# A change to a kernel

A Trainium2 kernel in raw Bass. Each change is traced through the code before it is run; then its result is given, and at the end why.

## The inputs

From the reference program:

~~~python
D_MODEL = 1024
BATCH = 1
SEQ = 1024
DEPTH = 1
N_BRANCH = 4
BW = 256
EPS = 1e-6
RWKV_HEADS = 4
RWKV_HEAD = BW // RWKV_HEADS
RWKV_DECAY_LORA = 64
RWKV_A_LORA = 64
RWKV_SHIFT_WIDTH = 3 * BW + RWKV_DECAY_LORA + RWKV_A_LORA
RWKV_LN_EPS = 64e-5
HGRN_HEADS = 4
HGRN_EXPAND = BW // HGRN_HEADS
HGRN_VHEAD = BW // HGRN_HEADS
HGRN_CHUNK = 64
RET_HEADS = 4
RET_VHEAD = BW // RET_HEADS
RET_QKHEAD = RET_VHEAD // 2
RET_QK = RET_HEADS * RET_QKHEAD
RET_CHUNK = 128
ROPE_BASE = 10000.0
LRU_BLOCKS = 4
LRU_BLOCK = BW // LRU_BLOCKS
CONV_WIDTH = 4
LRU_C = 8.0
IN_SPLITS = (
    BW, BW, BW, RWKV_DECAY_LORA, RWKV_A_LORA, BW,
    BW, BW, BW, BW,
    RET_QK, RET_QK, BW, BW,
    BW, BW,
    N_BRANCH * D_MODEL,
)
IN_WIDTH = sum(IN_SPLITS)
kernel_name = "hybrid_rwkv7_hgrn2_retnet_rglru_trunk"
~~~

The reference program's inputs, by name, type and shape:

~~~text
x: float32 [1, 1024, 1024]
c: float32 [1, 1024]
norm_g: float32 [1, 1024]
w_mod: float32 [1, 1024, 3072]
b_mod: float32 [1, 3072]
w_in: float32 [1, 1024, 7552]
rwkv_mu: float32 [1, 896]
rwkv_w0: float32 [1, 256]
rwkv_w2: float32 [1, 64, 256]
rwkv_a0: float32 [1, 256]
rwkv_a2: float32 [1, 64, 256]
rwkv_kk: float32 [1, 256]
rwkv_ka: float32 [1, 256]
rwkv_rk: float32 [1, 256]
rwkv_ln_g: float32 [1, 256]
rwkv_ln_b: float32 [1, 256]
hgrn_lb: float32 [1, 256]
hgrn_norm_g: float32 [1, 256]
ret_norm_g: float32 [1, 256]
lru_conv_w: float32 [1, 4, 256]
lru_conv_b: float32 [1, 256]
lru_wa: float32 [1, 4, 64, 64]
lru_ba: float32 [1, 256]
lru_wx: float32 [1, 4, 64, 64]
lru_bx: float32 [1, 256]
lru_lam: float32 [1, 256]
w_branch: float32 [1, 4, 256, 1024]
w_out: float32 [1, 1024, 1024]
final_g: float32 [1024]
~~~

## The kernel

This version passes the check below. Parts that the changes do not touch are left out, as marked.

~~~python
from contextlib import ExitStack
import numpy as np
import concourse.bass as bass
from concourse import mybir
F32 = mybir.dt.float32
F32R = mybir.dt.float32r
ACT = mybir.ActivationFunctionType
ALU = mybir.AluOpType
P = 128
T = 1024
D = 1024
BW = 256
KT = D // P
HALF = 512
NT = T // P
C = 64
RET_SCALE = 32 ** -0.5
EPS = 1e-6
RWKV_LN_EPS = 64e-5
LEVELS = (64, 32, 16, 8, 4, 2, 1)
NLOW = 6
AR, AK, AV, AWA, AG = 0, 2, 4, 6, 7
BQ, BF, BI, BG = 9, 11, 13, 15
CQ, CK, CV, CG = 17, 18, 19, 21
DX, DG = 23, 25
MG = 27
PARAMS = (("c", 8), ("norm_g", 8), ("b_mod", 16), ("mu", 7), ("w0", 2), ("a0", 2), ("kk", 2), ("ka", 2),
          ("rk", 2), ("ln_g", 2), ("ln_b", 2), ("lb", 2), ("hgrn_g", 2), ("ret_g", 2), ("conv_w", 8),
          ("conv_b", 2), ("ba", 2), ("bx", 2), ("lam", 2), ("eps", 1), ("ln_eps", 1), ("gamma_c", 1))
TABLES = (("ident", 128), ("blockones", 128), ("perm", 128), ("xi", 128), ("zeta", 128), ("decay", 512),
          ("low", NLOW * 32), ("m_rwkv", 128), ("lev", 6 * 64), ("up1", 64), ("eye64", 64), ("ret_head", 4))
def columns(fields):
    at, n = {}, 0
    for name, k in fields:
        at[name] = (n, n + k)
        n += k
    return at, n
PCOL, NPAR = columns(PARAMS)
TCOL, NTAB = columns(TABLES)
PROJ = {DX: 0, DX + 1: 1, DG: 2, DG + 1: 3, AR: 8, AR + 1: 9, AK: 10, AK + 1: 11, AV: 12, AV + 1: 13, AWA: 16,
        CQ: 20, CK: 21, CG: 6, CG + 1: 7, CV: 6, CV + 1: 7, BI: 10, BI + 1: 11, BQ: 0, BQ + 1: 1, AG: 2, AG + 1: 3,
        BG: 10, BG + 1: 11}
TIME_MAJOR = {CV: (22, 0), CV + 1: (22, 1), BI: (8, 0), BI + 1: (8, 1)}
GATED = (DG, DG + 1, CG, CG + 1, AG, AG + 1, BG, BG + 1)
BULK_D = [DX, DX + 1, DG, DG + 1]
BULK_A = [AR, AR + 1, AK, AK + 1, AV, AV + 1, AWA]
BULK_C = [CQ, CK, CV, CV + 1, CG, CG + 1]
BULK_B = [BF, BF + 1, AG, AG + 1, BI, BI + 1, BQ, BQ + 1, BG, BG + 1]
MERGE_BRANCHES = (3, 2, 0, 1)
MERGE_TILES = [(b, m) for b in MERGE_BRANCHES for m in (4, 5, 6, 7, 2, 3, 0, 1)]
BULK = (BULK_D + BULK_A + BULK_C + [MG + 8 * b + m for b, m in MERGE_TILES[:16]] + BULK_B
        + [MG + 8 * b + m for b, m in MERGE_TILES[16:]])
BULK_AT = {ct: n for n, ct in enumerate(BULK)}
Y_SLOT = {3: 2, 2: 6, 0: 2, 1: 10}
MERGED = 16
def build(nc, ins, out_d):
    x_d, w_mod_d, w_in_d, w_branch_d, w_out_d = (ins[n] for n in ("x", "w_mod", "w_in", "w_branch", "w_out"))
    with ExitStack() as ctx:
        def sb(name, shape, dt=F32):
            return ctx.enter_context(nc.sbuf_tensor(name, shape, dt))
        def sem(name):
            return ctx.enter_context(nc.semaphore(name))
        counts = {}
        def after(s):
            counts[s.name] = counts.get(s.name, 0) + 1
            return counts[s.name]
# ... lines 67 to 143 left out
        s_b_z_ready = sem("b_z_ready")
        s_b_o_ready = sem("b_o_ready")
        s_b_s_ready = sem("b_s_ready")
        s_b_p_ready = sem("b_p_ready")
        s_b_scores_done = sem("b_scores_done")
        s_b_o_done = sem("b_o_done")
        s_b_ke_ready = sem("b_ke_ready")
        s_b_snew_done = sem("b_snew_done")
# ... lines 152 to 184 left out
        s_b_d_ready = sem("b_d_ready")
        s_b_e_ready = sem("b_e_ready")
# ... lines 187 to 196 left out
        s_vector_step = sem("vector_step")
# ... lines 198 to 209 left out
        slots = sb("slots", [P, 24, T])
# ... lines 211 to 216 left out
        small = sb("small", [P, 80])
        bank = [ctx.enter_context(nc.psum_tensor(f"bank{i}", [P, HALF], F32)) for i in range(8)]
        def slot(i):
            return slots[:, i, :]
        def pair(i):
            return slots[:, i:i + 2, :]
        def pc(name, j=0):
            a = PCOL[name][0] + j
            return par[:, a:a + 1]
        def pcs(name):
            a, b = PCOL[name]
            return par[:, a:b]
        def tb(name):
            a, b = TCOL[name]
            return tab[:, a:b]
        def st(a, n):
            return stage[:, a:a + n]
# ... lines 234 to 236 left out
        sc1, sc2, sc3, sc4 = (small[:, a:a + 2] for a in (46, 48, 50, 52))
        ssq2, rs2 = small[:, 54:62], small[:, 62:70]
        ones = small[:, 70:71]
        e_last = small[:, 72:74]
        acc = slots[:, 0:2, :].rearrange("p a t -> p (a t)")
        w_mod = [slots[:, 2 + 2 * i:4 + 2 * i, :].rearrange("p a t -> p (a t)") for i in range(4)]
        hn_f32 = [st(HALF * i, HALF) for i in range(4)]
# ... lines 244 to 261 left out
        def m13(h):
            return m_all[:, h % 2, 0, h // 2, :]
        def m24(h):
            return m_all[:, h % 2, 1, h // 2, :]
        xx = st(3844, 512).rearrange("p (a h t) -> p a h t", a=2, h=4)
        G = st(4356, 128)
        v_lev = b_hat.rearrange("p g t -> p (g t)").rearrange("p (h t) -> p h t", h=4)
        w_t = k_hat.rearrange("p g t -> p (g t)")
        p_sb = b_end.rearrange("p g t -> p (g t)")
        u_sb = k_end.rearrange("p g t -> p (g t)")
        sig = [st(4484 + 512 * n, 512) for n in range(2)]
        dz = st(0, 9 * 256).rearrange("p (l j t) -> p l j t", l=9, j=2)
        ke_tm = st(2304, 256)
        h_diag = st(2560, 128).rearrange("p (h t) -> p h t", h=4)
        h_p = st(2688, 512).rearrange("p (h t) -> p h t", h=4)
        h_prod = st(3200, 384).rearrange("p (j l t) -> p j l t", j=2, l=NLOW)
        h_s = st(3584, 128)
        h_qe = st(3712, 256).rearrange("p (j t) -> p j t", j=2)
        b_f = [st(T * j, T) for j in range(2)]
        b_f_raw = [st(2304 + T * j, T) for j in range(2)]
        b_reset = st(4352, T)
        OUT_W = (12, 13, 14, 15, 8, 9, 0, 1)
        def over(name, at, dt=F32):
            return nc.alloc_sbuf_tensor_at(name, [P, T], dt, offset=at)[:, :]
        row = 4 * T
# ... lines 287 to 339 left out
            def split_out_w(k):
                pool.wait_ge(s_x_landed[k], 32)
                if k < 4:
                    pool.wait_ge(s_y_ready[1], 4)
                else:
                    pool.wait_ge(s_gate_acc, 8)
                nc.gpsimd.tensor_copy(out_w_hi[k], out_w_raw[k]).then_inc(s_pool_step, 1)
                pool.wait_ge(s_pool_step, after(s_pool_step))
                nc.gpsimd.tensor_tensor(out_w_lo[k], out_w_raw[k], out_w_hi[k].bitcast(F32), ALU.subtract).then_inc(s_out_w_ready, 1)
# ... lines 349 to 379 left out
        def _(pe):
# ... lines 381 to 396 left out
            def turn_tile(ct):
                bi = BULK_AT[ct]
                for n in range(2):
                    pe.wait_ge(s_evac, 2 * bi + n + 1)
                    for i4 in range(4):
                        last = pe.transpose(bank[(0 if bi % 2 == 0 else 2) + n][:, i4 * P:(i4 + 1) * P],
                                            slot(PROJ[ct])[:, n * HALF + i4 * P:n * HALF + (i4 + 1) * P], ident)
                    last.then_inc(s_tm_turned, 1)
                state["turned"] += 1
# ... lines 406 to 429 left out
            def project_part(part):
                bi = state["bi"]
                if part == 0:
                    pe.wait_ge(s_evac, 2 * bi - 2)
                    if BULK[bi - 2] in TIME_MAJOR:
                        pe.wait_ge(s_tm_ready, 4)
                stream(bi, BULK[bi], (0, 1) if bi % 2 == 0 else (2, 3), (part,))
            def fill(count):
                for _ in range(count):
                    merge_piece(state["piece"] % 10)
                    state["piece"] += 1
# ... lines 441 to 511 left out
            def head_sums(src, turn):
                for j in range(2):
                    pe.wait_ge(s_squares, 2 * turn + j + 1)
                    for n in range(2):
                        mm(bank[4 + 2 * j + n][:, :], blockones,
                           slot(src + j)[:, n * HALF:(n + 1) * HALF], start=True, stop=True).then_inc(s_head_sums, 1)
# ... lines 518 to 539 left out
            def ret_scores(i):
                pe.wait_ge(s_ret_q_ready, i + 1)
                if i >= 2:
                    pe.wait_ge(s_ret_p_ready, i - 1)
                mm(bank[5 + i % 2][:, :], slot(21)[:, i * P:(i + 1) * P], ret_q[i % 2], start=True, stop=True).then_inc(s_ret_s_done, 1)
# ... lines 545 to 568 left out
            def turn(o, src):
                return pe.transpose(o, src, ident)
# ... lines 571 to 602 left out
            def each(f):
                for h in range(4):
                    for c in range(2):
                        last = f(h, slice(64 * c, 64 * c + 64), c)
                return last
# ... lines 608 to 691 left out
            for i in range(NT):
                ts = slice(i * P, (i + 1) * P)
                pe.wait_ge(s_b_z_ready, i + 1)
                if i:
                    pe.wait_ge(s_b_o_ready, i)
                    pe.wait_ge(s_b_s_ready, 2 * i + 1)
                    pe.wait_ge(s_b_p_ready, i)
                turn(bank[6][:, 0:128], dz[:, 8, 0, :])
                turn(bank[6][:, 128:256], dz[:, 8, 1, :])
                halves = [slice(64 * hh, 64 * hh + 64) for hh in range(2)]
                for j in range(2):
                    for hh, r in enumerate(halves):
                        mm(bank[4 + hh][0:64, 384 + j * 64:448 + j * 64], dz[r, 0, j, 0:64], dz[r, 0, j, 64:128],
                           start=True, stop=True)
                for j in range(2):
                    for nb in (0, 2):
                        for hh, r in enumerate(halves):
                            mm(bank[6 + hh][32 * nb:32 * nb + 32, 256 + j * 32:288 + j * 32],
                               dz[r, 1, j, 32 * nb:32 * nb + 32], dz[r, 1, j, 32 * nb + 32:32 * nb + 64],
                               start=True, stop=True, tile_position=(64 * hh, 32 * nb))
                for j in range(2):
                    for l in range(NLOW):
                        for nb in range(4):
                            for hh, r in enumerate(halves):
                                if l < 5:
                                    z = dz[r, 2 + l, j, 32 * nb:32 * nb + 32]
                                    lhs, rhs = z, z
                                else:
                                    cs = slice(i * P + 32 * nb, i * P + 32 * nb + 32)
                                    lhs, rhs = slot(12 + j)[r, cs], slot(0 + j)[r, cs]
                                c0 = j * 192 + l * 32
                                last = mm(bank[4 + hh][32 * nb:32 * nb + 32, c0:c0 + 32], lhs, rhs, start=True,
                                          stop=True, tile_position=(64 * hh, 32 * nb))
                last.then_inc(s_b_scores_done, 2)
                fill(3)
                pe.wait_ge(s_b_p_ready, i + 1)
                pe.wait_ge(s_b_s_ready, 2 * i + 1)
                for h in range(4):
                    j, r = h // 2, slice(64 * (h % 2), 64 * (h % 2) + 64)
                    mm(bank[7][r, j * P:(j + 1) * P], h_s[r, j * 64:j * 64 + 64], h_qe[r, j, :], start=(j == 0),
                       stop=False, skip_group_check=True)
                for h in range(4):
                    j, r = h // 2, slice(64 * (h % 2), 64 * (h % 2) + 64)
                    last = mm(bank[7][r, j * P:(j + 1) * P], v_b[:, i, 64 * h:64 * h + 64], h_p[:, h, :],
                              start=False, stop=True, skip_group_check=True)
                last.then_inc(s_b_o_done, 1)
                pe.wait_ge(s_b_ke_ready, i + 1)
                for h in range(4):
                    j, r = h // 2, slice(64 * (h % 2), 64 * (h % 2) + 64)
                    hc = slice(64 * h, 64 * h + 64)
                    last = mm(bank[6][r, 384 + j * 64:448 + j * 64], ke_tm[:, hc], v_b[:, i, hc], start=True, stop=True)
                last.then_inc(s_b_snew_done, 1)
                fill(7 if i + 1 < NT else 4)
            pe.wait_ge(s_b_s_ready, 17)
            for n in range(2):
                for j in range(2):
# ... lines 748 to 773 left out
        def _(act):
            act.dma_start(ident, ins["tables"][:, 0:P]).then_inc(s_ident_landed, 16)
            def halves(n):
                return slice(n * HALF, (n + 1) * HALF)
            act.wait_ge(s_params_landed, 16)
            nc.scalar.activation(cond, pcs("c"), ACT.Silu).then_inc(s_cond_ready, 1)
            act.wait_ge(s_cond_ready, after(s_cond_ready))
            def squares_of_x(n):
                for i in range(4 * n, 4 * n + 4):
                    act.wait_ge(s_x_landed[i], 16)
                    nc.scalar.activation(scratch, slot(MERGED + i), ACT.Square, accum_out=ssq[:, i:i + 1])\
                        .then_inc(s_x_squares, 1)
                    act.wait_ge(s_x_squares, after(s_x_squares))
                half = slice(4 * n, 4 * n + 4)
                nc.scalar.activation(rs[:, half], ssq[:, half], ACT.Sqrt, scale=1.0 / D, bias=pc("eps"))\
                    .then_inc(s_x_rms, 1)
                act.wait_ge(s_x_rms, after(s_x_rms))
            def normalise_x(n):
                act.wait_ge(s_rs_ready, n + 1)
                for i in range(4 * n, 4 * n + 4):
                    nc.scalar.activation(slot(MERGED + i), slot(MERGED + i), ACT.Copy, scale=rs[:, i:i + 1])\
                        .then_inc(s_xn_ready, 1)
                    act.wait_ge(s_xn_ready, after(s_xn_ready))
# ... lines 797 to 800 left out
            for u in range(16):
                n, k = u // 8, u % 8
                act.wait_ge(s_hn_f32_ready, u + 1)
                nc.scalar.activation(hn_hi[:, k, halves(n)], hn_f32[u % 4], ACT.Copy).then_inc(s_hn_hi_ready, 1)
                act.wait_ge(s_hn_hi_ready, after(s_hn_hi_ready))
            act.wait_ge(s_lam_abs, 1)
            nc.scalar.activation(sc2, sc1, ACT.Exp, scale=-1.0).then_inc(s_lam_exp, 1)
            act.wait_ge(s_lam_exp, after(s_lam_exp))
            act.wait_ge(s_lb_shifted, 1)
            nc.scalar.activation(lball, sc4, ACT.Exp).then_inc(s_lb_exp, 1)
            act.wait_ge(s_lb_exp, after(s_lb_exp))
            state = {"bi": 0, "merge": 0}
            def evac(count):
                for _ in range(count):
                    bi = state["bi"]
                    ct = BULK[bi]
                    banks = (0, 1) if bi % 2 == 0 else (2, 3)
                    for n in range(2):
                        act.wait_ge(s_proj_done, 2 * bi + n + 1)
                        src = bank[banks[n]][:, :]
                        if ct in (BF, BF + 1):
                            nc.scalar.activation(b_f_raw[ct - BF][:, halves(n)], src, ACT.Copy).then_inc(s_evac, 1)
                            act.wait_ge(s_evac, after(s_evac))
                        else:
                            nc.scalar.activation(slot(PROJ[ct])[:, halves(n)], src,
                                                 ACT.Silu if ct in GATED else ACT.Copy).then_inc(s_evac, 1)
                            act.wait_ge(s_evac, after(s_evac))
                    state["bi"] += 1
            def evac_turned(ct, turned):
                bi = BULK_AT[ct]
                s0, j = TIME_MAJOR[ct]
                dst = pair(s0).rearrange("p a t -> p (a t)").rearrange("p (i c) -> p i c", i=NT)
                for n in range(2):
                    act.wait_ge(s_tm_turned, 2 * turned + n + 1)
                    nc.scalar.activation(dst[:, 4 * n:4 * n + 4, j * P:(j + 1) * P],
                                         bank[(0 if bi % 2 == 0 else 2) + n][:, :].rearrange("p (i c) -> p i c", c=P),
                                         ACT.Copy).then_inc(s_tm_ready, 1)
                    act.wait_ge(s_tm_ready, after(s_tm_ready))
            def merge_gate():
                bi, mi = state["bi"], state["merge"]
                for n in range(2):
                    act.wait_ge(s_proj_done, 2 * bi + n + 1)
                    if mi:
                        act.wait_ge(s_merged, 2 * (mi - 1) + n + 1)
                    nc.scalar.activation(sig[n], bank[n][:, :], ACT.Sigmoid).then_inc(s_evac, 1)
                    act.wait_ge(s_evac, after(s_evac))
                state["bi"] += 1
                state["merge"] += 1
# ... lines 849 to 913 left out
            def squares(src, tmp):
                for j in range(2):
                    nc.scalar.activation(slot(tmp + j), slot(src + j), ACT.Square).then_inc(s_squares, 1)
                    act.wait_ge(s_squares, after(s_squares))
            def roots(tmp, turn, scale, eps):
                for j in range(2):
                    act.wait_ge(s_head_sums, 4 * turn + 2 * j + 2)
                    for n in range(2):
                        nc.scalar.activation(slot(tmp + j)[:, halves(n)], bank[4 + 2 * j + n][:, :],
                                             ACT.Sqrt, scale=scale, bias=pc(eps)).then_inc(s_roots, 1)
                        act.wait_ge(s_roots, after(s_roots))
            def decays(i):
# ... lines 926 to 942 left out
            for i in range(NT):
                act.wait_ge(s_a_tm1_done, i + 1)
                nc.scalar.activation(tm1, bank[4][:, :], ACT.Copy).then_inc(s_a_tm_ready, 1)
                act.wait_ge(s_a_tm_ready, after(s_a_tm_ready))
                act.wait_ge(s_a_tm2_done, i + 1)
                nc.scalar.activation(tm2, bank[5][:, :], ACT.Copy).then_inc(s_a_tm_ready, 1)
                act.wait_ge(s_a_tm_ready, after(s_a_tm_ready))
                merge_gate()
                act.wait_ge(s_a_p_done, i + 1)
                nc.scalar.activation(p_sb, bank[4][:, 0:256], ACT.Copy).then_inc(s_a_p_ready, 1)
                act.wait_ge(s_a_p_ready, after(s_a_p_ready))
                act.wait_ge(s_a_w_done, i + 1)
# ... lines 955 to 958 left out
                act.wait_ge(s_a_u_done, i + 1)
                nc.scalar.activation(u_sb, bank[5][:, 0:256], ACT.Copy).then_inc(s_a_u_ready, 1)
                act.wait_ge(s_a_u_ready, after(s_a_u_ready))
                for c in range(2):
# ... lines 963 to 986 left out
            evac(1)
            roots(6, 2, 1.0 / 64, "ln_eps")
            act.wait_ge(s_b_d_ready, 1)
            nc.scalar.activation(dz[:, :, :, :], dz[:, :, :, :], ACT.Exp).then_inc(s_b_e_ready, 1)
            act.wait_ge(s_b_e_ready, after(s_b_e_ready))
            evac(1)
            act.wait_ge(s_a_bonus_done, 4)
# ... lines 994 to 998 left out
                nc.scalar.activation(slot(12 + j), b_f_raw[j], ACT.Sigmoid, scale=-1.0).then_inc(s_b_k_sig, 1)
                act.wait_ge(s_b_k_sig, after(s_b_k_sig))
            evac(2)
            for i in range(NT):
                act.wait_ge(s_b_scores_done, 2 * i + 1)
                nc.scalar.activation(ke_tm, bank[6][:, 0:256], ACT.Copy).then_inc(s_b_ke_ready, 1)
                act.wait_ge(s_b_ke_ready, after(s_b_ke_ready))
                act.wait_ge(s_b_o_done, i + 1)
                nc.scalar.activation(pair(6)[:, :, i * P:(i + 1) * P],
                                     bank[7][:, 0:256].rearrange("p (j t) -> p j t", j=2), ACT.Copy)\
                    .then_inc(s_b_o_ready, 1)
                act.wait_ge(s_b_o_ready, after(s_b_o_ready))
                if i + 1 < NT:
                    act.wait_ge(s_b_d_ready, i + 2)
                    nc.scalar.activation(dz[:, :, :, :], dz[:, :, :, :], ACT.Exp).then_inc(s_b_e_ready, 1)
                    act.wait_ge(s_b_e_ready, after(s_b_e_ready))
                    merge_gate()
            for n in range(2):
                for j in range(2):
                    nc.scalar.activation(slot(12 + j)[:, halves(n)], slot(6 + j)[:, halves(n)], ACT.Square)\
                        .then_inc(s_squares, 1)
                    act.wait_ge(s_squares, after(s_squares))
            for n in range(2):
                for j in range(2):
                    act.wait_ge(s_head_sums, 12 + 2 * n + j + 1)
                    nc.scalar.activation(slot(12 + j)[:, halves(n)], bank[4 + 2 * j + n][:, :], ACT.Sqrt,
                                         scale=1.0 / 64, bias=pc("eps")).then_inc(s_roots, 1)
                    act.wait_ge(s_roots, after(s_roots))
            merge_gate()
# ... lines 1028 to 1040 left out
            def split_merged(tt):
                if tt >= 2:
                    act.wait_ge(s_out_done, 2 * (tt - 1))
                nc.scalar.activation(merged_hi[tt % 2].rearrange("p (k t) -> p k t", t=P),
                                     slots[:, MERGED:MERGED + KT, tt * P:(tt + 1) * P], ACT.Copy)\
                    .then_inc(s_merged_hi_ready, 1)
                act.wait_ge(s_merged_hi_ready, after(s_merged_hi_ready))
# ... lines 1048 to 1071 left out
        def _(dve):
            def halves(n):
                return slice(n * HALF, (n + 1) * HALF)
            MUL, ADD, SUB, MAX = ALU.mult, ALU.add, ALU.subtract, ALU.max
# ... lines 1076 to 1259 left out
            def by_chunk(ap):
                return ap.rearrange("p (i t) -> p i t", t=P)
            def over_chunks(name):
                return tb(name).unsqueeze(1).to_broadcast([P, NT, P])
# ... lines 1264 to 1272 left out
            def ret_mask_q(i):
                q_all = slot(20)[:, i * P:(i + 1) * P].unsqueeze(1).to_broadcast([P, 4, P])
                if i >= 2:
                    dve.wait_ge(s_ret_s_done, i - 1)
                nc.vector.tensor_tensor(ret_q[i % 2], q_all, heads.to_broadcast([P, 4, P]), MUL)\
                    .then_inc(s_ret_q_ready, 1)
                dve.wait_ge(s_ret_q_ready, after(s_ret_q_ready))
# ... lines 1280 to 1303 left out
            def normed(o, tmp, turn, gain, g, final):
                for j in range(2):
                    dve.wait_ge(s_roots, 4 * turn + 2 * j + 2)
                    nc.vector.reciprocal(slot(tmp + j), slot(tmp + j)).then_inc(s_vector_step, 1)
                    dve.wait_ge(s_vector_step, after(s_vector_step))
                    nc.vector.tensor_tensor(slot(o + j), slot(o + j), slot(tmp + j), MUL).then_inc(s_vector_step, 1)
                    dve.wait_ge(s_vector_step, after(s_vector_step))
                    nc.vector.scalar_tensor_tensor(out=slot(g + j), in0=slot(o + j), scalar=pc(gain, j),
                                                   in1=slot(g + j), op0=MUL, op1=MUL).then_inc(final, 1)
                    dve.wait_ge(final, after(final))
# ... lines 1314 to 1316 left out
            def merge():
                mi = state["merge"]
                b, m = MERGE_TILES[mi]
                bi = BULK_AT[MG + 8 * b + m]
                for n in range(2):
                    dve.wait_ge(s_evac, 2 * bi + n + 1)
                    dve.wait_ge(s_br_done, 2 * mi + n + 1)
                    o = slot(MERGED + m)[:, halves(n)]
                    if mi == 4 and n == 0:
                        dve.wait_ge(s_y_ready[2], 2)
                    if mi < 8:
                        nc.vector.tensor_tensor(o, sig[n], bank[2 + n][:, :], MUL).then_inc(s_merged, 1)
                        dve.wait_ge(s_merged, after(s_merged))
                    else:
                        nc.vector.tensor_tensor(sig[n], sig[n], bank[2 + n][:, :], MUL).then_inc(s_vector_step, 1)
                        dve.wait_ge(s_vector_step, after(s_vector_step))
                        nc.vector.tensor_tensor(o, o, sig[n], ADD).then_inc(s_merged, 1)
                        dve.wait_ge(s_merged, after(s_merged))
                state["merge"] += 1
# ... lines 1336 to 1339 left out
                def four(s):
                    return pair(s)[:, :, tsl].rearrange("p j (c t) -> p j c t", t=C)
                def jc(ap):
                    return ap.rearrange("p (j c) t -> p j c t", c=2)
# ... lines 1344 to 1370 left out
                def heads_of(a, par):
                    return xx[:, a, :, :].rearrange("p (j o) t -> p j o t", o=2)[:, :, par, :]
# ... lines 1373 to 1380 left out
                def lev(l):
                    return tb("lev")[:, l * C:(l + 1) * C].unsqueeze(1).to_broadcast([P, 4, C])
# ... lines 1383 to 1458 left out
                nc.vector.tensor_tensor_scan(slot(14 + j), b_reset, b_f[j], 0.0, MUL, ADD).then_inc(s_b_scanned, 1)
                dve.wait_ge(s_b_scanned, after(s_b_scanned))
            def exponents(i):
                b = pair(14)[:, :, i * P:(i + 1) * P]
                for li, hl in enumerate(LEVELS):
                    nb = 64 // hl
                    bb = b.rearrange("p j (n s) -> p j n s", s=2 * hl)
                    zz = dz[:, li, :, :].rearrange("p j (n s) -> p j n s", s=2 * hl)
                    mid = bb[:, :, :, hl - 1:hl].to_broadcast([P, 2, nb, hl])
                    nc.vector.tensor_tensor(zz[:, :, :, 0:hl], mid, bb[:, :, :, 0:hl], SUB).then_inc(s_vector_step, 1)
                    dve.wait_ge(s_vector_step, after(s_vector_step))
                    nc.vector.tensor_tensor(zz[:, :, :, hl:2 * hl], bb[:, :, :, hl:2 * hl], mid, SUB)\
                        .then_inc(s_vector_step, 1)
                    dve.wait_ge(s_vector_step, after(s_vector_step))
                nc.vector.tensor_copy(dz[:, 7, :, :], b).then_inc(s_vector_step, 1)
                dve.wait_ge(s_vector_step, after(s_vector_step))
                nc.vector.tensor_tensor(dz[:, 8, :, :], b[:, :, P - 1:P].to_broadcast([P, 2, P]), b, SUB)\
                    .then_inc(s_b_d_ready, 1)
                dve.wait_ge(s_b_d_ready, after(s_b_d_ready))
            exponents(0)
            for j in range(2):
# ... lines 1480 to 1484 left out
                dve.wait_ge(s_vector_step, after(s_vector_step))
                nc.vector.tensor_scalar(y, y, pc("ln_g", j), pc("ln_b", j), MUL, ADD).then_inc(s_vector_step, 1)
                dve.wait_ge(s_vector_step, after(s_vector_step))
                for n in range(2):
# ... lines 1489 to 1497 left out
            for j in range(2):
# ... lines 1499 to 1501 left out
                dve.wait_ge(s_vector_step, after(s_vector_step))
            nc.vector.memset(h_p, 0.0).then_inc(s_vector_step, 1)
            dve.wait_ge(s_vector_step, after(s_vector_step))
            nc.vector.memset(h_s, 0.0).then_inc(s_b_s_ready, 1)
            dve.wait_ge(s_b_s_ready, after(s_b_s_ready))
            def decayed(i):
                tsl = slice(i * P, (i + 1) * P)
                dve.wait_ge(s_b_e_ready, i + 1)
                q, k = pair(0)[:, :, tsl], pair(12)[:, :, tsl]
                for li, hl in enumerate(LEVELS):
                    zz = dz[:, li, :, :].rearrange("p j (n s) -> p j n s", s=2 * hl)
                    kk = k.rearrange("p j (n s) -> p j n s", s=2 * hl)
                    qq = q.rearrange("p j (n s) -> p j n s", s=2 * hl)
                    nc.vector.tensor_tensor(zz[:, :, :, 0:hl], zz[:, :, :, 0:hl], kk[:, :, :, 0:hl], MUL)\
                        .then_inc(s_vector_step, 1)
                    dve.wait_ge(s_vector_step, after(s_vector_step))
                    nc.vector.tensor_tensor(zz[:, :, :, hl:2 * hl], zz[:, :, :, hl:2 * hl],
                                            qq[:, :, :, hl:2 * hl], MUL).then_inc(s_vector_step, 1)
                    dve.wait_ge(s_vector_step, after(s_vector_step))
                nc.vector.tensor_copy(e_last, dz[:, 7, :, P - 1:P].rearrange("p j t -> p (j t)"))\
                    .then_inc(s_vector_step, 1)
                dve.wait_ge(s_vector_step, after(s_vector_step))
                nc.vector.tensor_tensor(h_qe, dz[:, 7, :, :], q, MUL).then_inc(s_vector_step, 1)
                dve.wait_ge(s_vector_step, after(s_vector_step))
                nc.vector.tensor_tensor(dz[:, 8, :, :], dz[:, 8, :, :], k, MUL).then_inc(s_b_z_ready, 1)
                dve.wait_ge(s_b_z_ready, after(s_b_z_ready))
            decayed(0)
            for i in range(NT):
                low = tb("low").rearrange("p (l t) -> p l t", l=NLOW)
                hd4 = h_diag.rearrange("p (j o) t -> p j o t", o=2)
                hp4 = h_p.rearrange("p (j o) t -> p j o t", o=2)
                for hh in range(2):
                    dve.wait_ge(s_b_scores_done, 2 * i + hh + 1)
                    for j in range(2):
                        nc.vector.tensor_tensor(h_prod[:, j],
                                                bank[4 + hh][:, j * 192:(j + 1) * 192].rearrange( "p (l t) -> p l t", l=NLOW),
                                                low, MUL).then_inc(s_vector_step, 1)
                        dve.wait_ge(s_vector_step, after(s_vector_step))
                    nc.vector.tensor_reduce(hd4[:, :, hh, :], h_prod.rearrange("p j l t -> p j t l"),
                                            mybir.AxisListType.X, ADD).then_inc(s_vector_step, 1)
                    dve.wait_ge(s_vector_step, after(s_vector_step))
                    nc.vector.tensor_copy(hp4[0:64, :, hh, 64:128],
                                          bank[4 + hh][0:64, 384:512].rearrange("p (j t) -> p j t", j=2))\
                        .then_inc(s_vector_step, 1)
                    dve.wait_ge(s_vector_step, after(s_vector_step))
                    dve.wait_ge(s_b_ke_ready, i + 1)
                    for nb in (0, 2):
                        r = slice(32 * nb, 32 * nb + 32)
                        nc.vector.tensor_copy(hp4[r, :, hh, 32 * nb + 32:32 * nb + 64],
                                              bank[6 + hh][r, 256:320].rearrange("p (j t) -> p j t", j=2))\
                            .then_inc(s_vector_step, 1)
                        dve.wait_ge(s_vector_step, after(s_vector_step))
                for nb in range(4):
                    r = slice(32 * nb, 32 * nb + 32)
                    nc.vector.tensor_copy(h_p[r, :, 32 * nb:32 * nb + 32], h_diag[r, :, :])\
                        .then_inc(s_vector_step if nb < 3 else s_b_p_ready, 1)
                    dve.wait_ge(s_vector_step if nb < 3 else s_b_p_ready, after(s_vector_step if nb < 3 else s_b_p_ready))
                if i + 1 < NT:
                    exponents(i + 1)
                dve.wait_ge(s_b_snew_done, i + 1)
                for j in range(2):
                    nc.vector.scalar_tensor_tensor(out=h_s[:, j * 64:(j + 1) * 64],
                                                   in0=h_s[:, j * 64:(j + 1) * 64],
                                                   scalar=e_last[:, j:j + 1],
                                                   in1=bank[6][:, 384 + j * 64:448 + j * 64], op0=MUL,
                                                   op1=ADD).then_inc(s_b_s_ready, 1)
                    dve.wait_ge(s_b_s_ready, after(s_b_s_ready))
                if i + 1 < NT:
                    decayed(i + 1)
                    merge()
            dve.wait_ge(s_b_o_ready, NT)
            for j in range(2):
                nc.vector.scalar_tensor_tensor(out=slot(10 + j), in0=slot(6 + j), scalar=pc("hgrn_g", j),
                                               in1=slot(10 + j), op0=MUL, op1=MUL).then_inc(s_vector_step, 1)
                dve.wait_ge(s_vector_step, after(s_vector_step))
            for n in range(2):
# ... lines 1578 to 1607 left out
            def split_merged(tt):
                dve.wait_ge(s_merged_hi_ready, tt + 1)
                tt_hi = merged_hi[tt % 2].rearrange("p (k t) -> p k t", t=P)
                nc.vector.tensor_tensor(merged_lo[tt % 2].rearrange("p (k t) -> p k t", t=P),
                                        slots[:, MERGED:MERGED + KT, tt * P:(tt + 1) * P],
                                        tt_hi.bitcast(F32), SUB).then_inc(s_merged_lo_ready, 1)
                dve.wait_ge(s_merged_lo_ready, after(s_merged_lo_ready))
            split_merged(0)
# ... lines 1616 to 1636 left out
TAB_DMAS = 48
# ... lines 1638 to 1659 left out
    low = [(ks // (2 * l) == qs // (2 * l)) & (ks % (2 * l) < l) & (qs % (2 * l) >= l) for l in LEVELS[2:]]
# ... lines 1661 to 1674 left out
def kernel(**inputs):
# ... lines 1676 to 1679 left out
    def cols(v):
        return v.reshape(-1, P).T
# ... lines 1682 to 1699 left out
    ins = {n[3:]: nc.dram_tensor(n, v.shape, F32, kind="ExternalInput").ap() for n, v in arrays.items()}
    out = nc.dram_tensor("out", (1, T, D), F32, kind="ExternalOutput").ap()
# ... lines 1702 to 1705 left out
~~~

## The check

Each version is built for the chip and then run in the instruction-level simulator with its race detector on. The run must end, and the outputs must be finite and agree with the reference within bounds. A version can fail by a data race, a semaphore race, a deadlock, NaN or inf, wrong values, a read of memory that it has not written, or a refusal by the build. The simulator fills memory that was never written with NaN and refuses most reads of bytes that still belong to an earlier tile. The race detector takes semaphore waits and drains, with what follows from them, as order. Queue order serves between TensorE's matmuls and transposes, except in the row-tile case below; on another engine it does not order a compute instruction's write after an earlier compute instruction's read, whatever the distance. It also counts as data races, when nothing orders them, two engines on one PSUM bank and 32-partition quadrant, reads included; two matmuls from different row tiles of one tiling mode into one bank and quadrant; and two Pool instructions in which different Q7 cores both read or both write the same 16 partitions, the cores being counted from each operand's start partition. A wait on an engine's compute instruction covers its earlier compute instructions. Most reads of SBUF or PSUM bytes last written under another tensor's name are refused, padding included.

## Change 1, to the kernel above

~~~diff
--- before.py
+++ after.py
@@ -145,6 +145,7 @@
         s_b_o_ready = sem("b_o_ready")
         s_b_s_ready = sem("b_s_ready")
         s_b_p_ready = sem("b_p_ready")
+        s_b_diag_ready = sem("b_diag_ready")
         s_b_scores_done = sem("b_scores_done")
         s_b_o_done = sem("b_o_done")
         s_b_ke_ready = sem("b_ke_ready")
@@ -237,7 +238,7 @@
         sc1, sc2, sc3, sc4 = (small[:, a:a + 2] for a in (46, 48, 50, 52))
         ssq2, rs2 = small[:, 54:62], small[:, 62:70]
         ones = small[:, 70:71]
-        e_last = small[:, 72:74]
+        e_last = [small[:, 72 + 2 * i:74 + 2 * i] for i in range(2)]
         acc = slots[:, 0:2, :].rearrange("p a t -> p (a t)")
         w_mod = [slots[:, 2 + 2 * i:4 + 2 * i, :].rearrange("p a t -> p (a t)") for i in range(4)]
         hn_f32 = [st(HALF * i, HALF) for i in range(4)]
@@ -270,13 +271,14 @@
         p_sb = b_end.rearrange("p g t -> p (g t)")
         u_sb = k_end.rearrange("p g t -> p (g t)")
         sig = [st(4484 + 512 * n, 512) for n in range(2)]
-        dz = st(0, 9 * 256).rearrange("p (l j t) -> p l j t", l=9, j=2)
+        dz = [buf.rearrange("p (l j t) -> p l j t", l=9, j=2)
+              for buf in (st(0, 9 * 256), slots[:, 4:7, :].rearrange("p a t -> p (a t)")[:, 0:9 * 256])]
         ke_tm = st(2304, 256)
         h_diag = st(2560, 128).rearrange("p (h t) -> p h t", h=4)
         h_p = st(2688, 512).rearrange("p (h t) -> p h t", h=4)
         h_prod = st(3200, 384).rearrange("p (j l t) -> p j l t", j=2, l=NLOW)
         h_s = st(3584, 128)
-        h_qe = st(3712, 256).rearrange("p (j t) -> p j t", j=2)
+        h_qe = [st(3712 + 256 * i, 256).rearrange("p (j t) -> p j t", j=2) for i in range(2)]
         b_f = [st(T * j, T) for j in range(2)]
         b_f_raw = [st(2304 + T * j, T) for j in range(2)]
         b_reset = st(4352, T)
@@ -695,26 +697,30 @@
                 if i:
                     pe.wait_ge(s_b_o_ready, i)
                     pe.wait_ge(s_b_s_ready, 2 * i + 1)
-                    pe.wait_ge(s_b_p_ready, i)
-                turn(bank[6][:, 0:128], dz[:, 8, 0, :])
-                turn(bank[6][:, 128:256], dz[:, 8, 1, :])
+                    pe.wait_ge(s_b_p_ready, 7 * i)
+                zd = dz[i % 2]
+                turn(bank[6][:, 0:128], zd[:, 8, 0, :])
+                turn(bank[6][:, 128:256], zd[:, 8, 1, :])
                 halves = [slice(64 * hh, 64 * hh + 64) for hh in range(2)]
                 for j in range(2):
                     for hh, r in enumerate(halves):
-                        mm(bank[4 + hh][0:64, 384 + j * 64:448 + j * 64], dz[r, 0, j, 0:64], dz[r, 0, j, 64:128],
-                           start=True, stop=True)
+                        c0 = 256 + hh * 128 + j * 64
+                        mm(bank[7][0:64, c0:c0 + 64], zd[r, 0, j, 0:64], zd[r, 0, j, 64:128], start=True, stop=True)
                 for j in range(2):
                     for nb in (0, 2):
                         for hh, r in enumerate(halves):
-                            mm(bank[6 + hh][32 * nb:32 * nb + 32, 256 + j * 32:288 + j * 32],
-                               dz[r, 1, j, 32 * nb:32 * nb + 32], dz[r, 1, j, 32 * nb + 32:32 * nb + 64],
-                               start=True, stop=True, tile_position=(64 * hh, 32 * nb))
+                            c0 = 256 + hh * 64 + j * 32
+                            mm(bank[6][32 * nb:32 * nb + 32, c0:c0 + 32], zd[r, 1, j, 32 * nb:32 * nb + 32],
+                               zd[r, 1, j, 32 * nb + 32:32 * nb + 64], start=True, stop=True,
+                               tile_position=(64 * hh, 32 * nb))
                 for j in range(2):
+                    if j == 1:
+                        fill(1)
                     for l in range(NLOW):
                         for nb in range(4):
                             for hh, r in enumerate(halves):
                                 if l < 5:
-                                    z = dz[r, 2 + l, j, 32 * nb:32 * nb + 32]
+                                    z = zd[r, 2 + l, j, 32 * nb:32 * nb + 32]
                                     lhs, rhs = z, z
                                 else:
                                     cs = slice(i * P + 32 * nb, i * P + 32 * nb + 32)
@@ -722,13 +728,13 @@
                                 c0 = j * 192 + l * 32
                                 last = mm(bank[4 + hh][32 * nb:32 * nb + 32, c0:c0 + 32], lhs, rhs, start=True,
                                           stop=True, tile_position=(64 * hh, 32 * nb))
-                last.then_inc(s_b_scores_done, 2)
-                fill(3)
-                pe.wait_ge(s_b_p_ready, i + 1)
+                last.then_inc(s_b_scores_done, 1)
+                fill(4)
+                pe.wait_ge(s_b_p_ready, 7 * i + 7)
                 pe.wait_ge(s_b_s_ready, 2 * i + 1)
                 for h in range(4):
                     j, r = h // 2, slice(64 * (h % 2), 64 * (h % 2) + 64)
-                    mm(bank[7][r, j * P:(j + 1) * P], h_s[r, j * 64:j * 64 + 64], h_qe[r, j, :], start=(j == 0),
+                    mm(bank[7][r, j * P:(j + 1) * P], h_s[r, j * 64:j * 64 + 64], h_qe[i % 2][r, j, :], start=(j == 0),
                        stop=False, skip_group_check=True)
                 for h in range(4):
                     j, r = h // 2, slice(64 * (h % 2), 64 * (h % 2) + 64)
@@ -741,7 +747,7 @@
                     hc = slice(64 * h, 64 * h + 64)
                     last = mm(bank[6][r, 384 + j * 64:448 + j * 64], ke_tm[:, hc], v_b[:, i, hc], start=True, stop=True)
                 last.then_inc(s_b_snew_done, 1)
-                fill(7 if i + 1 < NT else 4)
+                fill(5 if i + 1 < NT else 2)
             pe.wait_ge(s_b_s_ready, 17)
             for n in range(2):
                 for j in range(2):
@@ -987,7 +993,7 @@
             evac(1)
             roots(6, 2, 1.0 / 64, "ln_eps")
             act.wait_ge(s_b_d_ready, 1)
-            nc.scalar.activation(dz[:, :, :, :], dz[:, :, :, :], ACT.Exp).then_inc(s_b_e_ready, 1)
+            nc.scalar.activation(dz[0][:, :, :, :], dz[0][:, :, :, :], ACT.Exp).then_inc(s_b_e_ready, 1)
             act.wait_ge(s_b_e_ready, after(s_b_e_ready))
             evac(1)
             act.wait_ge(s_a_bonus_done, 4)
@@ -999,23 +1005,42 @@
                 nc.scalar.activation(slot(12 + j), b_f_raw[j], ACT.Sigmoid, scale=-1.0).then_inc(s_b_k_sig, 1)
                 act.wait_ge(s_b_k_sig, after(s_b_k_sig))
             evac(2)
+            hp4 = h_p.rearrange("p (j o) t -> p o j t", o=2)
             for i in range(NT):
-                act.wait_ge(s_b_scores_done, 2 * i + 1)
+                if i + 1 < NT:
+                    act.wait_ge(s_b_d_ready, i + 2)
+                    zd = dz[(i + 1) % 2]
+                    nc.scalar.activation(zd[:, :, :, :], zd[:, :, :, :], ACT.Exp).then_inc(s_b_e_ready, 1)
+                    act.wait_ge(s_b_e_ready, after(s_b_e_ready))
+                act.wait_ge(s_b_scores_done, i + 1)
                 nc.scalar.activation(ke_tm, bank[6][:, 0:256], ACT.Copy).then_inc(s_b_ke_ready, 1)
                 act.wait_ge(s_b_ke_ready, after(s_b_ke_ready))
+                nc.scalar.activation(hp4[0:64, :, :, 64:128],
+                                     bank[7][0:64, 256:512].rearrange("p (o j t) -> p o j t", o=2, j=2), ACT.Copy)\
+                    .then_inc(s_b_p_ready, 1)
+                act.wait_ge(s_b_p_ready, after(s_b_p_ready))
+                for nb in (0, 2):
+                    r = slice(32 * nb, 32 * nb + 32)
+                    nc.scalar.activation(hp4[r, :, :, 32 * nb + 32:32 * nb + 64],
+                                         bank[6][r, 256:384].rearrange("p (o j t) -> p o j t", o=2, j=2), ACT.Copy)\
+                        .then_inc(s_b_p_ready, 1)
+                    act.wait_ge(s_b_p_ready, after(s_b_p_ready))
+                act.wait_ge(s_b_diag_ready, 2 * i + 2)
+                for nb in range(4):
+                    r = slice(32 * nb, 32 * nb + 32)
+                    nc.scalar.activation(h_p[r, :, 32 * nb:32 * nb + 32], h_diag[r, :, :], ACT.Copy)\
+                        .then_inc(s_b_p_ready, 1)
+                    act.wait_ge(s_b_p_ready, after(s_b_p_ready))
                 act.wait_ge(s_b_o_done, i + 1)
-                nc.scalar.activation(pair(6)[:, :, i * P:(i + 1) * P],
+                nc.scalar.activation(pair(14)[:, :, i * P:(i + 1) * P],
                                      bank[7][:, 0:256].rearrange("p (j t) -> p j t", j=2), ACT.Copy)\
                     .then_inc(s_b_o_ready, 1)
                 act.wait_ge(s_b_o_ready, after(s_b_o_ready))
                 if i + 1 < NT:
-                    act.wait_ge(s_b_d_ready, i + 2)
-                    nc.scalar.activation(dz[:, :, :, :], dz[:, :, :, :], ACT.Exp).then_inc(s_b_e_ready, 1)
-                    act.wait_ge(s_b_e_ready, after(s_b_e_ready))
                     merge_gate()
             for n in range(2):
                 for j in range(2):
-                    nc.scalar.activation(slot(12 + j)[:, halves(n)], slot(6 + j)[:, halves(n)], ACT.Square)\
+                    nc.scalar.activation(slot(12 + j)[:, halves(n)], slot(14 + j)[:, halves(n)], ACT.Square)\
                         .then_inc(s_squares, 1)
                     act.wait_ge(s_squares, after(s_squares))
             for n in range(2):
@@ -1459,20 +1484,20 @@
                 nc.vector.tensor_tensor_scan(slot(14 + j), b_reset, b_f[j], 0.0, MUL, ADD).then_inc(s_b_scanned, 1)
                 dve.wait_ge(s_b_scanned, after(s_b_scanned))
             def exponents(i):
-                b = pair(14)[:, :, i * P:(i + 1) * P]
+                b, zd = pair(14)[:, :, i * P:(i + 1) * P], dz[i % 2]
                 for li, hl in enumerate(LEVELS):
                     nb = 64 // hl
                     bb = b.rearrange("p j (n s) -> p j n s", s=2 * hl)
-                    zz = dz[:, li, :, :].rearrange("p j (n s) -> p j n s", s=2 * hl)
+                    zz = zd[:, li, :, :].rearrange("p j (n s) -> p j n s", s=2 * hl)
                     mid = bb[:, :, :, hl - 1:hl].to_broadcast([P, 2, nb, hl])
                     nc.vector.tensor_tensor(zz[:, :, :, 0:hl], mid, bb[:, :, :, 0:hl], SUB).then_inc(s_vector_step, 1)
                     dve.wait_ge(s_vector_step, after(s_vector_step))
                     nc.vector.tensor_tensor(zz[:, :, :, hl:2 * hl], bb[:, :, :, hl:2 * hl], mid, SUB)\
                         .then_inc(s_vector_step, 1)
                     dve.wait_ge(s_vector_step, after(s_vector_step))
-                nc.vector.tensor_copy(dz[:, 7, :, :], b).then_inc(s_vector_step, 1)
-                dve.wait_ge(s_vector_step, after(s_vector_step))
-                nc.vector.tensor_tensor(dz[:, 8, :, :], b[:, :, P - 1:P].to_broadcast([P, 2, P]), b, SUB)\
+                nc.vector.tensor_copy(zd[:, 7, :, :], b).then_inc(s_vector_step, 1)
+                dve.wait_ge(s_vector_step, after(s_vector_step))
+                nc.vector.tensor_tensor(zd[:, 8, :, :], b[:, :, P - 1:P].to_broadcast([P, 2, P]), b, SUB)\
                     .then_inc(s_b_d_ready, 1)
                 dve.wait_ge(s_b_d_ready, after(s_b_d_ready))
             exponents(0)
@@ -1507,9 +1532,9 @@
             def decayed(i):
                 tsl = slice(i * P, (i + 1) * P)
                 dve.wait_ge(s_b_e_ready, i + 1)
-                q, k = pair(0)[:, :, tsl], pair(12)[:, :, tsl]
+                q, k, zd = pair(0)[:, :, tsl], pair(12)[:, :, tsl], dz[i % 2]
                 for li, hl in enumerate(LEVELS):
-                    zz = dz[:, li, :, :].rearrange("p j (n s) -> p j n s", s=2 * hl)
+                    zz = zd[:, li, :, :].rearrange("p j (n s) -> p j n s", s=2 * hl)
                     kk = k.rearrange("p j (n s) -> p j n s", s=2 * hl)
                     qq = q.rearrange("p j (n s) -> p j n s", s=2 * hl)
                     nc.vector.tensor_tensor(zz[:, :, :, 0:hl], zz[:, :, :, 0:hl], kk[:, :, :, 0:hl], MUL)\
@@ -1518,60 +1543,47 @@
                     nc.vector.tensor_tensor(zz[:, :, :, hl:2 * hl], zz[:, :, :, hl:2 * hl],
                                             qq[:, :, :, hl:2 * hl], MUL).then_inc(s_vector_step, 1)
                     dve.wait_ge(s_vector_step, after(s_vector_step))
-                nc.vector.tensor_copy(e_last, dz[:, 7, :, P - 1:P].rearrange("p j t -> p (j t)"))\
+                nc.vector.tensor_copy(e_last[i % 2], zd[:, 7, :, P - 1:P].rearrange("p j t -> p (j t)"))\
                     .then_inc(s_vector_step, 1)
                 dve.wait_ge(s_vector_step, after(s_vector_step))
-                nc.vector.tensor_tensor(h_qe, dz[:, 7, :, :], q, MUL).then_inc(s_vector_step, 1)
-                dve.wait_ge(s_vector_step, after(s_vector_step))
-                nc.vector.tensor_tensor(dz[:, 8, :, :], dz[:, 8, :, :], k, MUL).then_inc(s_b_z_ready, 1)
+                nc.vector.tensor_tensor(h_qe[i % 2], zd[:, 7, :, :], q, MUL).then_inc(s_vector_step, 1)
+                dve.wait_ge(s_vector_step, after(s_vector_step))
+                nc.vector.tensor_tensor(zd[:, 8, :, :], zd[:, 8, :, :], k, MUL).then_inc(s_b_z_ready, 1)
                 dve.wait_ge(s_b_z_ready, after(s_b_z_ready))
             decayed(0)
+            exponents(1)
+            low = tb("low").rearrange("p (l t) -> p l t", l=NLOW)
+            hd4 = h_diag.rearrange("p (j o) t -> p j o t", o=2)
             for i in range(NT):
-                low = tb("low").rearrange("p (l t) -> p l t", l=NLOW)
-                hd4 = h_diag.rearrange("p (j o) t -> p j o t", o=2)
-                hp4 = h_p.rearrange("p (j o) t -> p j o t", o=2)
+                dve.wait_ge(s_b_scores_done, i + 1)
                 for hh in range(2):
-                    dve.wait_ge(s_b_scores_done, 2 * i + hh + 1)
                     for j in range(2):
                         nc.vector.tensor_tensor(h_prod[:, j],
                                                 bank[4 + hh][:, j * 192:(j + 1) * 192].rearrange( "p (l t) -> p l t", l=NLOW),
                                                 low, MUL).then_inc(s_vector_step, 1)
                         dve.wait_ge(s_vector_step, after(s_vector_step))
+                    if i and hh == 0:
+                        dve.wait_ge(s_b_p_ready, 7 * i)
                     nc.vector.tensor_reduce(hd4[:, :, hh, :], h_prod.rearrange("p j l t -> p j t l"),
-                                            mybir.AxisListType.X, ADD).then_inc(s_vector_step, 1)
-                    dve.wait_ge(s_vector_step, after(s_vector_step))
-                    nc.vector.tensor_copy(hp4[0:64, :, hh, 64:128],
-                                          bank[4 + hh][0:64, 384:512].rearrange("p (j t) -> p j t", j=2))\
-                        .then_inc(s_vector_step, 1)
-                    dve.wait_ge(s_vector_step, after(s_vector_step))
-                    dve.wait_ge(s_b_ke_ready, i + 1)
-                    for nb in (0, 2):
-                        r = slice(32 * nb, 32 * nb + 32)
-                        nc.vector.tensor_copy(hp4[r, :, hh, 32 * nb + 32:32 * nb + 64],
-                                              bank[6 + hh][r, 256:320].rearrange("p (j t) -> p j t", j=2))\
-                            .then_inc(s_vector_step, 1)
-                        dve.wait_ge(s_vector_step, after(s_vector_step))
-                for nb in range(4):
-                    r = slice(32 * nb, 32 * nb + 32)
-                    nc.vector.tensor_copy(h_p[r, :, 32 * nb:32 * nb + 32], h_diag[r, :, :])\
-                        .then_inc(s_vector_step if nb < 3 else s_b_p_ready, 1)
-                    dve.wait_ge(s_vector_step if nb < 3 else s_b_p_ready, after(s_vector_step if nb < 3 else s_b_p_ready))
+                                            mybir.AxisListType.X, ADD).then_inc(s_b_diag_ready, 1)
+                    dve.wait_ge(s_b_diag_ready, after(s_b_diag_ready))
                 if i + 1 < NT:
-                    exponents(i + 1)
+                    decayed(i + 1)
                 dve.wait_ge(s_b_snew_done, i + 1)
                 for j in range(2):
                     nc.vector.scalar_tensor_tensor(out=h_s[:, j * 64:(j + 1) * 64],
                                                    in0=h_s[:, j * 64:(j + 1) * 64],
-                                                   scalar=e_last[:, j:j + 1],
+                                                   scalar=e_last[i % 2][:, j:j + 1],
                                                    in1=bank[6][:, 384 + j * 64:448 + j * 64], op0=MUL,
                                                    op1=ADD).then_inc(s_b_s_ready, 1)
                     dve.wait_ge(s_b_s_ready, after(s_b_s_ready))
+                if i + 2 < NT:
+                    exponents(i + 2)
                 if i + 1 < NT:
-                    decayed(i + 1)
                     merge()
             dve.wait_ge(s_b_o_ready, NT)
             for j in range(2):
-                nc.vector.scalar_tensor_tensor(out=slot(10 + j), in0=slot(6 + j), scalar=pc("hgrn_g", j),
+                nc.vector.scalar_tensor_tensor(out=slot(10 + j), in0=slot(14 + j), scalar=pc("hgrn_g", j),
                                                in1=slot(10 + j), op0=MUL, op1=MUL).then_inc(s_vector_step, 1)
                 dve.wait_ge(s_vector_step, after(s_vector_step))
             for n in range(2):
~~~

### Trace

1. Hunks in order.
- New semaphore `s_b_diag_ready`.
- `e_last` becomes two views, `small` columns 72:74 and 74:76.
- `dz` becomes two buffers: stage 0:2304, and slots 4, 5 plus 256 columns of slot 6. `h_qe` becomes two, stage 3712:3968 and 3968:4224.
- PE: waits `s_b_p_ready` at `7 * i`. The level-0 products move from `bank[4 + hh]` to `bank[7]` columns 256:512. The level-1 products move from `bank[6 + hh]` to `bank[6]` columns 256:384. `s_b_scores_done` rises by 1 rather than 2. The fills become 1, 4 and 5 (2 on the last trip).
- ACT: Exp of the next chunk first, then `ke_tm`, the seven `h_p` copies, and the output into pair(14).
- DVE: `exponents` and `decayed` alternate buffers. The `h_p` copies leave, the reduces signal `s_b_diag_ready`, and `decayed(i + 1)` moves ahead of the state update.
- The tail reads slots 14 and 15 instead of 6 and 7.

2. Semaphore counts. Per trip ACT gives `s_b_p_ready` 1 + 2 + 4 = 7. PE waits 7 at i=0, 28 at i=3 and 56 at i=7 (`7 * i + 7`), and `7 * i` at the top. `s_b_scores_done` is 1 per trip, and both readers wait `i + 1`. `s_b_diag_ready` gets 2 per trip, and ACT waits `2 * i + 2`: 2, 8, 16. `s_b_s_ready` starts at 1 and gains 2 per trip, so `2 * i + 1` and the final 17 agree. Each of these has a single incrementing engine.

3. Can the new order deadlock? DVE runs decayed(0), then exponents(1), giving `s_b_d_ready` 2. ACT at i=0 waits for 2, does Exp, then waits scores_done 1, which PE gives after z_ready 1. DVE signals diag 2, ACT finishes p_ready 7, and PE proceeds to o and snew. DVE's decayed(1) needs e_ready 2, given before ACT's wait on scores. At i=6 ACT waits d_ready 8, produced by exponents(7) at the end of DVE trip 5. At i=7 there is no Exp. Fill totals stay 10 per trip (3+7 against 1+4+5) and 7 on the last (3+4 against 1+4+2). The body of `merge_piece` is left out, so its own waits cannot be checked. No cycle appears in the printed waits.

4. Is a `dz` buffer overwritten while read? exponents(i+2) writes `dz[i % 2]` after DVE's wait `s_b_snew_done, i + 1`. That snew matmul is later in the PE queue than the scores of chunk i, and a wait covers earlier ones. DVE's own reads in decayed(i) were waited on. `h_qe[i % 2]` is rewritten by decayed(i+2), after snew i+1 and so after its matmul reads. `e_last[i % 2]` is read before decayed(i+2). These are ordered.

5. First use of the new space. `h_qe[1]` overlaps `b_f_raw[1]` (stage 3328:4352), which ACT's Sigmoid reads. decayed(1) waits e_ready 2, and ACT issues that Exp after waiting on those sigmoids. Stage 4224 is below `sig` at 4484, and `small` has 80 columns. Slot 6 was the tmp of `roots(6, 2, ...)`. Earlier users of slots 4 and 5 lie in left-out lines and are not guessed at.

6. Output in pair(14): does chunk i clobber the scanned sums? ACT writes chunk i after `s_b_o_done, i + 1`, which follows z_ready i+1 and so exponents(i). Later calls read only chunks after i. The tail reads slots 14 and 15 after all eight writes. `OUT_W` contains 14 and 15, and the DMA that loads them, with its wait, is left out.

7. `h_p` and `h_diag`. ACT writes `h_p` for chunk i+1 after waiting `s_b_o_done, i + 1`, so the matmuls of chunk i have read it. DVE rewrites `h_diag` after `s_b_p_ready, 7 * i`, when ACT's copies are over. The ACT views `p o j t` match column order `hh*128 + j*64` in bank 7 and `hh*64 + j*32` in bank 6. ACT reads PSUM, which is legal.

8. PSUM across engines. ACT reads banks 6 and 7 after scores_done. PE next writes bank 7 after p_ready `7 * i + 7` and bank 6 snew after that. DVE reads only banks 4 and 5 meanwhile. The next scores write bank 7 only after `s_b_o_ready`, and bank 6 after `s_b_s_ready`. This is in order.

9. PSUM within PE: do the merged banks still keep row tiles apart? At i=0, j=0 the level-0 loop issues:
- hh=0: `zd[0:64, 0, 0, 0:64]` and its partner, into `bank[7][0:64, 256:320]`;
- hh=1: `zd[64:128, 0, 0, 0:64]` and its partner, into `bank[7][0:64, 384:448]`.

Contraction starts at partition 0 for one and 64 for the other, so the row tiles are 0 and 64, both 64 rows high. Both outputs sit in bank 7, partitions 0:64, quadrants 0 and 1. No wait stands between them. The replaced line used `bank[4 + hh]`, one bank per row tile.

10. The level-1 loop repeats it explicitly. For nb=0 the two matmuls carry `tile_position=(64 * hh, 32 * nb)`, that is (0, 0) and (64, 0), and write `bank[6][0:32, 256:288]` and `bank[6][0:32, 320:352]`. For nb=2 the positions are (0, 64) and (64, 64), into partitions 64:96. Disjoint columns do not help. The Trainium skill's PSUM page says different row tiles may not access one bank at the same time, and that two TensorE writes from different row tiles of one tiling mode into one bank and quadrant raise PSUM_COLLISION. It reports wrong sums even in the narrow cases.

11. Does queue order close it? The tensor-engine page says tiles in different row groups run concurrently, starting about 4 ns apart. The check excepts row tiles from its TensorE queue order. Between hh=0 and hh=1 there is only the next `mm`, with no `pe.wait_ge`. The levels 2 and up still use `bank[4 + hh]` and stay apart. The o matmuls into bank 7 use output partitions `r` equal to their contraction half, so quadrants differ, and the snew matmuls contract over all 128 partitions.

12. Weighing. The semaphore and buffer rotation hold in the printed lines. The fault is steps 9 and 10: unordered row-tile pairs in one bank and quadrant, on every trip from i=0, first at the level-0 pair in bank 7. It depends on no schedule and precedes any possible hazard in the left-out weight load. The forecast is a data race of the PSUM bank kind.

Verdict before the run: it fails with a data race (chance of passing: 5 in 100).

### Result

The version failed with a data race.

~~~text
PsumBankConflict: PSUM bank conflict (core 0): PE WRITE(bank7) and the earlier PE WRITE(bank7) both use PSUM bank 7, partitions 0-31, and nothing orders them: the earlier instruction is PE instruction #4083 and engine PE is only synchronized with PE instructions through #4080. PSUM collision: two Tensor Engine matmuls from different row tiles (stationary operands at SBUF partitions 0 and 64, tiling mode 64x64) write the same PSUM bank quadrant (partitions 0-63 and 0-63) without ordering. The PE array runs different row tiles of one tiling mode concurrently; on trn2 this is NRT error 1004 (PSUM_COLLISION) at 4 or more fp32 columns per matmul and silently wrong sums at 1-2 columns.
Prior Instruction I-5675 :  PE Matmult out=[dt.float32@bank7_set+256:[[512, 64], [1, 64]]] in=[dt.float32@stage_set+64:[[5508, 64], [1, 64]], dt.float32@stage_set:[[5508, 64], [1, 64]]] start_tensor_calc=True stop_tensor_calc=True tile_size=(64, 64) tile_position=(0, 0) 
Current Instruction I-5676 :  PE Matmult out=[dt.float32@bank7_set+384:[[512, 64], [1, 64]]] in=[dt.float32@stage_set+352576:[[5508, 64], [1, 64]], dt.float32@stage_set+352512:[[5508, 64], [1, 64]]] start_tensor_calc=True stop_tensor_calc=True tile_size=(64, 64) tile_position=(64, 0) 
~~~

## Trying a fix

Steps 9 and 10 found this fault: #4083 is the hh=1 level-0 product, row tile 64, meeting the hh=0 product, row tile 0, in bank 7. Banks 6 and 7 must each take one row tile; bank 4 or 5 would set ACT's reads against DVE's.

~~~diff
--- before.py
+++ after.py
@@ -698,5 +698,5 @@
                     pe.wait_ge(s_b_o_ready, i)
                     pe.wait_ge(s_b_s_ready, 2 * i + 1)
-                    pe.wait_ge(s_b_p_ready, 7 * i)
+                    pe.wait_ge(s_b_p_ready, 10 * i)
                 zd = dz[i % 2]
                 turn(bank[6][:, 0:128], zd[:, 8, 0, :])
@@ -705,11 +705,11 @@
                 for j in range(2):
                     for hh, r in enumerate(halves):
-                        c0 = 256 + hh * 128 + j * 64
-                        mm(bank[7][0:64, c0:c0 + 64], zd[r, 0, j, 0:64], zd[r, 0, j, 64:128], start=True, stop=True)
+                        c0 = 384 + j * 64
+                        mm(bank[6 + hh][0:64, c0:c0 + 64], zd[r, 0, j, 0:64], zd[r, 0, j, 64:128], start=True, stop=True)
                 for j in range(2):
                     for nb in (0, 2):
                         for hh, r in enumerate(halves):
-                            c0 = 256 + hh * 64 + j * 32
-                            mm(bank[6][32 * nb:32 * nb + 32, c0:c0 + 32], zd[r, 1, j, 32 * nb:32 * nb + 32],
+                            c0 = 256 + j * 32
+                            mm(bank[6 + hh][32 * nb:32 * nb + 32, c0:c0 + 32], zd[r, 1, j, 32 * nb:32 * nb + 32],
                                zd[r, 1, j, 32 * nb + 32:32 * nb + 64], start=True, stop=True,
                                tile_position=(64 * hh, 32 * nb))
@@ -731,5 +731,5 @@
                 last.then_inc(s_b_scores_done, 1)
                 fill(4)
-                pe.wait_ge(s_b_p_ready, 7 * i + 7)
+                pe.wait_ge(s_b_p_ready, 10 * i + 10)
                 pe.wait_ge(s_b_s_ready, 2 * i + 1)
                 for h in range(4):
@@ -1016,14 +1016,15 @@
                 nc.scalar.activation(ke_tm, bank[6][:, 0:256], ACT.Copy).then_inc(s_b_ke_ready, 1)
                 act.wait_ge(s_b_ke_ready, after(s_b_ke_ready))
-                nc.scalar.activation(hp4[0:64, :, :, 64:128],
-                                     bank[7][0:64, 256:512].rearrange("p (o j t) -> p o j t", o=2, j=2), ACT.Copy)\
-                    .then_inc(s_b_p_ready, 1)
-                act.wait_ge(s_b_p_ready, after(s_b_p_ready))
-                for nb in (0, 2):
-                    r = slice(32 * nb, 32 * nb + 32)
-                    nc.scalar.activation(hp4[r, :, :, 32 * nb + 32:32 * nb + 64],
-                                         bank[6][r, 256:384].rearrange("p (o j t) -> p o j t", o=2, j=2), ACT.Copy)\
+                for hh in range(2):
+                    nc.scalar.activation(hp4[0:64, hh, :, 64:128],
+                                         bank[6 + hh][0:64, 384:512].rearrange("p (j t) -> p j t", j=2), ACT.Copy)\
                         .then_inc(s_b_p_ready, 1)
                     act.wait_ge(s_b_p_ready, after(s_b_p_ready))
+                    for nb in (0, 2):
+                        r = slice(32 * nb, 32 * nb + 32)
+                        nc.scalar.activation(hp4[r, hh, :, 32 * nb + 32:32 * nb + 64],
+                                             bank[6 + hh][r, 256:320].rearrange("p (j t) -> p j t", j=2), ACT.Copy)\
+                            .then_inc(s_b_p_ready, 1)
+                        act.wait_ge(s_b_p_ready, after(s_b_p_ready))
                 act.wait_ge(s_b_diag_ready, 2 * i + 2)
                 for nb in range(4):
@@ -1564,5 +1565,5 @@
                         dve.wait_ge(s_vector_step, after(s_vector_step))
                     if i and hh == 0:
-                        dve.wait_ge(s_b_p_ready, 7 * i)
+                        dve.wait_ge(s_b_p_ready, 10 * i)
                     nc.vector.tensor_reduce(hd4[:, :, hh, :], h_prod.rearrange("p j l t -> p j t l"),
                                             mybir.AxisListType.X, ADD).then_inc(s_b_diag_ready, 1)
~~~

Row tile 0 now writes only bank 6 and, at levels 0 and 1, row tile 64 only bank 7. Bank 6 columns 384:512 also hold the state product, but PE writes it after ACT's copies and DVE reads it before the next scores. The copies per trip are 2 + 4 + 4 = 10, and all three waits follow. The left-out weight load into slots 14 and 15, which now hold output until the tail, is the main remaining risk. Chance of passing: 74 in 100.

The patched version passed the check.

The run confirms that the patch cures the fault, adding no PE wait; it was not run on a chip. It gives up the joint copies: ACT issues three more per trip. "#4083 is the hh=1 level-0 product" is false: that is the earlier, hh=0 product. "Must" is too strong, since an ordering wait would also do. "Row tile 0 now writes only bank 6" is false beyond levels 0 and 1: it also writes banks 4 and 7.

## Why change 1 failed

The deciding rule, stated by the message and by the Trainium skill's PSUM page, is that two row tiles of one tiling mode must not write one bank and quadrant unordered. Before the change, `bank[4 + hh]` at level 0 and `bank[6 + hh]` at level 1 kept them apart. A chip would be harmed: at 64 columns per matmul the message and the page give error 1004.

The trace in hindsight. The verdict before the run was right. Step 9 decided it, and step 10 found the same fault at level 1, though no run reported or tested that loop alone.

Step 8 is false in "DVE reads only banks 4 and 5 meanwhile": `merge()` of the previous trip can still read `bank[2 + n]` then, harmlessly.

Step 11 is false in "The o matmuls into bank 7 use output partitions `r` equal to their contraction half": that fits the four `h_s` products; the four with `v_b` and `h_p` contract over all 128 partitions.

Steps 3, 5 and 6 left open `merge_piece`, earlier users of slots 4 and 5, and the weight load. The patched version keeps those choices, so the check accepts them.

To carry over. When matmul outputs are merged into fewer PSUM banks, compare the stationary operands' start partitions of every unordered pair sharing a bank and quadrant: different row tiles of one tiling mode need separate banks or quadrants, or a wait or drain that orders them, whatever their columns.
